# A change to a kernel

A Trainium2 kernel in Tile for eight cores. Each change is traced through the code before it is run; then its result is given, and at the end why.

## The inputs

From the reference program:

~~~python
D_MODEL = 1024
BATCH = 1
SEQ = 256
DEPTH = 2
RET_HEADS = 4
RET_DK = 64
RET_DV = 128
FOX_HEADS = 4
FOX_DH = 64
MEM_HEADS = 4
MEM_DH = 64
MEM_LEN = 256
D_MIX = RET_HEADS * RET_DV + FOX_HEADS * FOX_DH + MEM_HEADS * MEM_DH
RET_CHUNK = 128
Q_BLOCK = 128
D_FF = 2752
N_EXPERTS = 8
TOP_K = 2
ROPE_BASE = 10000.0
EPS = 1e-6
N_DENSE = (DEPTH + 1) // 2
N_MOE = DEPTH // 2
IN_SPLIT = (RET_HEADS * RET_DK, RET_HEADS * RET_DK, RET_HEADS * RET_DV, RET_HEADS * RET_DV,
            FOX_HEADS * FOX_DH, FOX_HEADS * FOX_DH, FOX_HEADS * FOX_DH, FOX_HEADS,
            MEM_HEADS * MEM_DH)
IN_COLS = sum(IN_SPLIT)
kernel_name = "hybrid_retention_fox_memory_moe_trunk"
_drawn_inputs = setup_float32
def setup_float32(seed: int = 0) -> dict:
    key = jax.random.key(0)
    ks = jax.random.split(key, 22)
    f32 = jnp.float32
    def w(k, shape, fan_in):
        return jax.random.normal(k, shape, f32) * (fan_in ** -0.5)
    def gain(k, shape):
        return 1.0 + 0.02 * jax.random.normal(k, shape, f32)
    return {
        "x": jax.random.normal(ks[0], (BATCH, SEQ, D_MODEL), f32),
        "mem": jax.random.normal(ks[1], (BATCH, MEM_LEN, D_MODEL), f32),
        "attn_norm_g": gain(ks[2], (DEPTH, D_MODEL)),
        "w_in": w(ks[3], (DEPTH, D_MODEL, IN_COLS), D_MODEL),
        "forget_bias": jax.random.uniform(ks[4], (DEPTH, FOX_HEADS), f32, minval=1.0, maxval=3.0),
        "fox_q_norm_g": gain(ks[5], (DEPTH, FOX_DH)),
        "fox_k_norm_g": gain(ks[6], (DEPTH, FOX_DH)),
        "mem_q_norm_g": gain(ks[7], (DEPTH, MEM_DH)),
        "mem_k_norm_g": gain(ks[8], (DEPTH, MEM_DH)),
        "mem_norm_g": gain(ks[9], (DEPTH, D_MODEL)),
        "w_mem_kv": w(ks[10], (DEPTH, D_MODEL, 2 * MEM_HEADS * MEM_DH), D_MODEL),
        "out_norm_g": gain(ks[11], (DEPTH, D_MIX)),
        "w_out": w(ks[12], (DEPTH, D_MIX, D_MODEL), D_MIX),
        "ffn_norm_g": gain(ks[13], (DEPTH, D_MODEL)),
        "dense_w_gate": w(ks[14], (N_DENSE, D_MODEL, D_FF), D_MODEL),
        "dense_w_up": w(ks[15], (N_DENSE, D_MODEL, D_FF), D_MODEL),
        "dense_w_down": w(ks[16], (N_DENSE, D_FF, D_MODEL), D_FF),
        "router_w": w(ks[17], (N_MOE, D_MODEL, N_EXPERTS), D_MODEL),
        "expert_w_gate": w(ks[18], (N_MOE, N_EXPERTS, D_MODEL, D_FF), D_MODEL),
        "expert_w_up": w(ks[19], (N_MOE, N_EXPERTS, D_MODEL, D_FF), D_MODEL),
        "expert_w_down": w(ks[20], (N_MOE, N_EXPERTS, D_FF, D_MODEL), D_FF),
    }
def setup_float32(seed=0):
    import zlib
    import numpy as np
    out = dict(_drawn_inputs(seed))
    spreads = {}
    factors = {'fox_k_norm_g': 4.857, 'mem_k_norm_g': 2.827}
    for name, (base, spread) in spreads.items():
        noise = np.random.default_rng([zlib.crc32(name.encode()), seed]).standard_normal(out[name].shape)
        drawn = base * np.exp(spread * noise) if base else spread * noise
        out[name] = __import__('jax').numpy.asarray(drawn.astype(out[name].dtype))
    for name, factor in factors.items():
        out[name] = (out[name] * factor).astype(out[name].dtype)
    return out
def setup_inputs():
    return {k: jnp.asarray(v).astype(jnp.bfloat16) for k, v in setup_float32(0).items()}
~~~

## The kernel

This version passes the check below.

~~~python
import math
import ml_dtypes
import numpy as np
import concourse.bass as bass
from concourse import mybir
ALL = ("core_a", "core_b", "hbm")
F32 = mybir.dt.float32
BF = mybir.dt.bfloat16
F16 = mybir.dt.float16
U32 = mybir.dt.uint32
AF = mybir.ActivationFunctionType
ALU = mybir.AluOpType
AX = mybir.AxisListType
EPS = 1e-6
P = 128
DFF = 2752
FS = DFF // 8
def input_shard_spec():
    return {
        "w_out": (None, None, ALL),
        "ffn_norm_g": (None, ALL),
        "dense_w_gate": (None, None, ALL),
        "dense_w_up": (None, None, ALL),
        "dense_w_down": (None, ALL, None),
        "expert_w_gate": (None, ALL, None, None),
        "expert_w_up": (None, ALL, None, None),
        "expert_w_down": (None, ALL, None, None),
    }
def _tables():
    f32 = np.zeros((8, P, 1024), np.float32)
    bf = np.zeros((8, P, 256 + 512 + 128 + 128 + 8), np.float32)
    half = 32
    inv = 10000.0 ** (-np.arange(half, dtype=np.float64) / half)
    for c in range(8):
        h, b = c // 2, c % 2
        lg = math.log(1.0 - 2.0 ** (-5.0 - h))
        q = b * P + np.arange(P)
        for blk in range(2):
            k = blk * P + np.arange(P)
            d = q[None, :] - k[:, None]
            f32[c, :, blk * P:(blk + 1) * P] = np.where(d >= 0, np.exp(lg * np.maximum(d, 0)), 0.0) / 8.0
        for off, pos in ((256, np.arange(256)), (768, q)):
            n = len(pos)
            ang = inv[:, None] * pos[None, :]
            f32[c, 0:32, off:off + n] = np.cos(ang)
            f32[c, 32:64, off:off + n] = np.cos(ang)
            f32[c, 0:32, off + n:off + 2 * n] = np.sin(ang)
            f32[c, 32:64, off + n:off + 2 * n] = -np.sin(ang)
        kk = np.arange(256)
        bf[c, :, 0:256] = np.where(kk[None, :] <= q[:, None], 0.0, -1e30)
        for jb in range(2):
            j = jb * P + np.arange(P)
            bf[c, :, 256 + jb * 256:512 + jb * 256] = (j[:, None] <= kk[None, :])
        bf[c, :, 768:896] = np.eye(P)
        bd = np.zeros((P, P))
        bd[:64, :64] = 1
        bd[64:, 64:] = 1
        bf[c, :, 896:1024] = bd
        bf[c, :, 1024] = c
    return f32, bf.astype(ml_dtypes.bfloat16)
def kernel(tc, ins, outs):
    nc = tc.nc
    pe, act, dve, pool = nc.tensor, nc.scalar, nc.vector, nc.gpsimd
    pid = nc.partition_id()
    hd = pid // 2
    b128 = (pid % 2) * P
    f32t, bft = _tables()
    ft_d = nc.inline_tensor(f32t, name="tabf")
    bt_d = nc.inline_tensor(bft, name="tabb")
    with tc.sbuf_pool(name="w", bufs=1) as wp, tc.sbuf_pool(name="s", bufs=1) as sp, \
            tc.sbuf_pool(name="t", bufs=2) as tp, \
            tc.sbuf_pool(name="u", bufs=1) as up, tc.sbuf_pool(name="a", bufs=1) as ap, tc.psum_pool(name="ps", bufs=8) as pp:
        cnt = [0]
        scope = ["g"]
        uoff = [10272 + 2048]
        aoff = [0]
        uid = [0]
        def U(shape, dt=BF, off=None):
            uid[0] += 1
            n = int(np.prod(shape[1:])) * (4 if dt == F32 else 2)
            o = uoff[0] if off is None else off
            if off is None:
                uoff[0] += (n + 31) // 32 * 32
            return up.tile(shape, dt, name=f"u{uid[0]}", offset=o)
        def enter(name, off=0):
            scope[0] = name
            cnt[0] = 0
            aoff[0] = off
        def W(shape, dt=BF, name=None):
            uid[0] += 1
            return wp.tile(shape, dt, name=name or f"w{uid[0]}")
        def S(shape, dt=F32):
            cnt[0] += 1
            if scope[0] == "g":
                return sp.tile(shape, dt, name=f"{scope[0]}{cnt[0]}")
            n = int(np.prod(shape[1:])) * (4 if dt in (F32, U32) else 2)
            o = aoff[0]
            aoff[0] += (n + 31) // 32 * 32
            return ap.tile(shape, dt, name=f"{scope[0]}{cnt[0]}", offset=o)
        def T(shape, dt=F32, tag="t"):
            return tp.tile(shape, dt, name=tag, bufs=1 if tag in ("junk", "fln", "nln", "mln", "mf", "xln", "oln") else 2)
        def PS(shape=None, dt=F32):
            return pp.tile(shape or [P, 512], dt, name="ps")
        x = ins["x"]
        xrow = U([P, 2, 1024])
        act.dma_start(out=xrow[:], in_=x[0].rearrange("(b p) d -> p b d", p=P))
        ft = W([P, 1024], F32)
        bt = W([P, 1032])
        act.dma_start(out=bt[:], in_=bt_d[bass.ds(pid, 1)].rearrange("o p n -> p (o n)"))
        vecA = W([8, P])
        pool.dma_start(out=vecA[:], in_=ins["attn_norm_g"][0].rearrange("(k p) -> k p", p=P))
        xsl = W([P, 2, P])
        pool.dma_start(out=xsl[:], in_=x[0][:, bass.ds(pid * P, P)].rearrange("(b p) d -> p b d", p=P))
        NV = 16 + 2 + 1 + 2 + 2 + 4
        vec = W([NV, P])
        V_MEM, V_FFN, V_ATT1, V_OR, V_OX, V_A, V_B = 0, 16, 18, 19, 21, 23, 25
        for l in range(2):
            pool.dma_start(out=vec[V_OR + l:V_OR + l + 1, :], in_=ins["out_norm_g"][l:l + 1, bass.ds(hd * P, P)])
            pool.dma_start(out=vec[V_OX + l:V_OX + l + 1, 0:64], in_=ins["out_norm_g"][l:l + 1, bass.ds(hd * 64 + 512, 64)])
            pool.dma_start(out=vec[V_OX + l:V_OX + l + 1, 64:128], in_=ins["out_norm_g"][l:l + 1, bass.ds(hd * 64 + 768, 64)])
        pool.dma_start(out=vec[V_A:V_A + 2, 0:64], in_=ins["mem_q_norm_g"][:, :])
        pool.dma_start(out=vec[V_A:V_A + 2, 64:128], in_=ins["fox_q_norm_g"][:, :])
        pool.dma_start(out=vec[V_B:V_B + 2, 0:64], in_=ins["mem_k_norm_g"][:, :])
        pool.dma_start(out=vec[V_B:V_B + 2, 64:128], in_=ins["fox_k_norm_g"][:, :])
        pool.dma_start(out=vec[V_MEM:V_MEM + 16, :], in_=ins["mem_norm_g"].rearrange("l (k p) -> (l k) p", p=P))
        pool.dma_start(out=vec[V_FFN:V_FFN + 2, :], in_=ins["ffn_norm_g"][:, :])
        pool.dma_start(out=vec[V_ATT1:V_ATT1 + 1, :], in_=ins["attn_norm_g"][1:2, bass.ds(pid * P, P)])
        fbr = W([1, 2])
        for l in range(2):
            pool.dma_start(out=fbr[0:1, l:l + 1], in_=ins["forget_bias"][l:l + 1, bass.ds(hd, 1)])
        act.dma_start(out=ft[:], in_=ft_d[bass.ds(pid, 1)].rearrange("o p n -> p (o n)"))
        wa, wv, wmem, wo = [], [], [], []
        def load_win(l):
            a = U([P, 8, 448], off=0)
            v = U([P, 8, 193], off=7168)
            src = ins["w_in"][l]
            def ld(dst, off, n):
                nc.sync.dma_start(out=dst, in_=src[:, bass.ds(off, n)].rearrange("(k p) c -> p k c", p=P))
            ld(a[:, :, 0:64], hd * 64 + 256, 64)
            ld(a[:, :, 64:128], hd * 64 + 1792, 64)
            ld(a[:, :, 128:192], hd * 64, 64)
            ld(a[:, :, 192:256], hd * 64 + 1536, 64)
            ld(a[:, :, 256:320], hd * 64 + 2308, 64)
            ld(v[:, :, 0:128], hd * 128 + 512, 128)
            ld(v[:, :, 128:192], hd * 64 + 2048, 64)
            ld(v[:, :, 192:193], hd + 2304, 1)
            ld(a[:, :, 320:448], hd * 128 + 1024, 128)
            wa.append(a)
            wv.append(v)
        memrow = U([P, 2, 1024])
        def load_wmem(l):
            m = W([P, 8, 128])
            src = ins["w_mem_kv"][l]
            for o in range(2):
                nc.sync.dma_start(out=m[:, :, o * 64:o * 64 + 64],
                                  in_=src[:, bass.ds(hd * 64 + o * 256, 64)].rearrange("(k p) c -> p k c", p=P))
            wmem.append(m)
        def load_wo(l):
            o = U([P, 8, P], off=10272)
            nc.sync.dma_start(out=o[:, 0:4, :], in_=ins["w_out"][l, 0:512].rearrange("(k p) d -> p k d", p=P))
            for i in range(2):
                nc.sync.dma_start(out=o[i * 64:i * 64 + 64, 4:8, :],
                                  in_=ins["w_out"][l, 512 + i * 256:768 + i * 256].rearrange("(k p) d -> p k d", p=64))
            wo.append(o)
        load_win(0)
        nc.sync.dma_start(out=memrow[:], in_=ins["mem"][0].rearrange("(b p) d -> p b d", p=P))
        load_wmem(0)
        load_wo(0)
        dg, du, dd = U([P, 8, FS]), U([P, 8, FS]), U([P, 3, 1024])
        nc.sync.dma_start(out=dg[:], in_=ins["dense_w_gate"][0].rearrange("(k p) f -> p k f", p=P))
        nc.sync.dma_start(out=du[:], in_=ins["dense_w_up"][0].rearrange("(k p) f -> p k f", p=P))
        nc.sync.dma_start(out=dd[:, 0:2, :], in_=ins["dense_w_down"][0, 0:256].rearrange("(k p) d -> p k d", p=P))
        nc.sync.dma_start(out=dd[0:88, 2, :], in_=ins["dense_w_down"][0, 256:344])
        rw = W([P, 8, 9])
        nc.sync.dma_start(out=rw[:, :, 0:8], in_=ins["router_w"][0].rearrange("(k p) e -> p k e", p=P))
        nc.sync.dma_start(out=rw[:, :, 8:9], in_=ins["router_w"][0][:, bass.ds(pid, 1)].rearrange("(k p) e -> p k e", p=P))
        eg, eu = W([P, 8, DFF]), W([P, 8, DFF])
        load_wmem(1)
        for k in range(0, 8, 2):
            for dst, nm in ((eg, "expert_w_gate"), (eu, "expert_w_up")):
                nc.sync.dma_start(out=dst[:, k:k + 2, :], in_=ins[nm][0, 0, k * P:(k + 2) * P].rearrange("(k p) f -> p k f", p=P))
        ident, bdiag = bt[:, 768:896], bt[:, 896:1024]
        onesf = W([P, P], F32)
        dve.memset(onesf[:], 1.0)
        onesb = W([P, P])
        dve.memset(onesb[:], 1.0)
        identf = W([P, P], F32)
        identh = W([P, P], F16)
        dve.tensor_copy(identh[:], ident)
        act.preload_act_table_set("natural_log_exp_and_others")
        dve.tensor_copy(identf[:], ident)
        def mm(out, lhsT, rhs, start=True, stop=True):
            pe.matmul(out, lhsT=lhsT, rhs=rhs, start=start, stop=stop)
        def rsqrt(out, in_, scale, bias, tag):
            act.activation(out, in_, AF.Ln, scale=scale, bias=bias)
            act.activation(out, out, AF.Exp, scale=-0.5)
        epsc = W([P, 1], F32)
        dve.memset(epsc[:], EPS)
        ybuf = [S([P, 8, 2, P], F16)] * 2
        xbuf = [S([P, 8, 256], F16) for _ in range(2)]
        xbuf.append(xbuf[0])
        pbuf = [S([8, 256], F32) for _ in range(3)]
        rsbuf = [S([P, 8, 256], F16)] * 2
        fin = ybuf[0][:].bitcast(BF)
        shared = [t[:] for t in ybuf[:1] + xbuf[:2] + pbuf + rsbuf[:1]]
        groups = [list(range(8))]
        with tc.collective(replica_groups=groups, shared_outs=shared, sems=11) as cc:
            sems = iter(cc.sems)
            def gather(dst, src, pat):
                s = next(sems)
                inc = cc.remote_dma_broadcast_einops(dst, src, remote_sem=s, repeat=pat)
                cc.wait_inc(s, inc, acquire=[dst])
            def a2a(dst, src):
                s = next(sems)
                inc = cc.remote_dma_broadcast_einops(dst, src, remote_sem=s, rearrange="R p S f -> S p R f")
                cc.wait_inc(s, inc, acquire=[dst])
            pv = PS([P, 8], BF)
            pe.transpose(pv[:], vecA[:], ident[0:8, 0:8])
            gA = S([P, 8])
            dve.tensor_copy(gA[:], pv[:])
            ssq = S([P, 2])
            junk = T([P, 1024], BF, tag="junk")
            act.activation(junk[:], xrow[:, 0, :], AF.Square, accum_out=ssq[:, 0:1])
            junk = T([P, 1024], BF, tag="junk")
            act.activation(junk[:], xrow[:, 1, :], AF.Square, accum_out=ssq[:, 1:2])
            part0 = S([1, 256])
            pr = PS()
            for b in range(2):
                mm(pr[0:1, b * P:(b + 1) * P], ssq[:, b:b + 1], identf[:])
            dve.tensor_copy(part0[:], pr[0:1, 0:256])
            xg0 = U([P, 8, 256], F16)
            for k2 in range(2):
                pt = PS([P, 4, 2, P], BF)
                for k in range(4):
                    for b in range(2):
                        pe.transpose(pt[:, k, b, :], xrow[:, b, (k2 * 4 + k) * P:(k2 * 4 + k + 1) * P], ident)
                for k in range(4):
                    kk = k2 * 4 + k
                    if k % 2 == 0:
                        act.activation(xg0[:, kk, :], pt[:, k].rearrange("p b t -> p (b t)"), AF.Copy, scale=gA[:, kk:kk + 1])
                    else:
                        dve.tensor_scalar(xg0[:, kk, :], pt[:, k].rearrange("p b t -> p (b t)"), gA[:, kk:kk + 1], None, ALU.mult)
            pv2 = PS([P, 64], BF)
            pe.transpose(pv2[:, 0:NV], vec[:], ident[0:NV, 0:NV])
            vc = S([P, NV])
            dve.tensor_copy(vc[:], pv2[:, 0:NV])
            gg = S([P, 2])
            dve.scalar_tensor_tensor(gg[:], vc[:, V_A:V_A + 2], 0.125, vc[:, V_B:V_B + 2], ALU.mult, ALU.mult)
            fbf = S([1, 2])
            dve.tensor_copy(fbf[:], fbr[:])
            pfb = PS()
            mm(pfb[:, 0:2], onesf[0:1, :], fbf[:])
            fb = S([P, 2])
            dve.tensor_copy(fb[:], pfb[:, 0:2])
            px = PS([P, 2, P], BF)
            for b in range(2):
                pe.transpose(px[:, b, :], xsl[:, b, :], ident)
            xres = S([P, 256])
            dve.tensor_copy(xres[:], px[:].rearrange("p b t -> p (b t)"))
            memg = [U([P, 8, 256], F16), U([P, 8, 256], F16, off=12320)]
            mssq = S([P, 2])
            for b in range(2):
                junk = T([P, 1024], BF, tag="junk")
                act.activation(junk[:], memrow[:, b, :], AF.Square, accum_out=mssq[:, b:b + 1])
            rmem = S([P, 2])
            rsqrt(rmem[:], mssq[:], 1.0 / 1024, epsc[:], "rm")
            pr = PS()
            for b in range(2):
                mb = T([P, 64], F32, tag="mb")
                dve.tensor_scalar(mb[:], onesf[:, 0:64], mssq[:, b:b + 1], None, ALU.mult)
                mm(pr[0:64, b * P:(b + 1) * P], mb[:], identf[:])
            epsm = S([64, 256], BF)
            dve.tensor_scalar(epsm[:], pr[0:64, 0:256], EPS / 16, 64 * EPS * EPS, ALU.mult, ALU.add)
            for k2 in range(2):
                pt = PS([P, 4, 2, P], BF)
                for k in range(4):
                    for b in range(2):
                        pe.transpose(pt[:, k, b, :], memrow[:, b, (k2 * 4 + k) * P:(k2 * 4 + k + 1) * P], ident)
                for l in range(2):
                    for k in range(4):
                        kk = k2 * 4 + k
                        g = vc[:, V_MEM + l * 8 + kk:V_MEM + l * 8 + kk + 1]
                        if (k + l) % 2 == 0:
                            act.activation(memg[l][:, kk, :], pt[:, k].rearrange("p b t -> p (b t)"), AF.Copy, scale=g)
                        else:
                            dve.tensor_scalar(memg[l][:, kk, :], pt[:, k].rearrange("p b t -> p (b t)"), g, None, ALU.mult)
            def mem_kv(l):
                enter(f"kv{l}", 24576)
                pk = PS()
                for k in range(8):
                    mm(pk[0:64, 0:256], wmem[l][:, k, 0:64], memg[l][:, k, :], k == 0, k == 7)
                sq = T([64, 256], BF, tag="msq")
                act.activation(sq[:], pk[0:64, 0:256], AF.Square)
                pn = PS()
                mm(pn[0:64, 0:256], onesb[0:64, 0:64], sq[:], True, False)
                mm(pn[0:64, 0:256], ident[0:64, 0:64], epsm[:], False, True)
                f = T([64, 256], F32, tag="mf")
                rsqrt(f[:], pn[0:64, 0:256], 1.0 / 64, 0.0, "mln")
                mk = W([64, 256], F16)
                dve.tensor_tensor(mk[:], pk[0:64, 0:256], f[:], ALU.mult)
                pvv = PS([P, 2, 64])
                for b in range(2):
                    for k in range(8):
                        mm(pvv[:, b, :], memg[l][:, k, b * P:(b + 1) * P], wmem[l][:, k, 64:128], k == 0, k == 7)
                mv = W([P, 2, 64], F16)
                for b in range(2):
                    dve.tensor_scalar(mv[:, b, :], pvv[:, b, :], rmem[:, b:b + 1], None, ALU.mult)
                return mk, mv
            def norms(part, K):
                pr = PS()
                mm(pr[:, 0:256], onesf[0:K, :], part[0:K, :])
                mm(pr[:, 256:384], onesf[0:K, :], part[0:K, bass.ds(b128, P)])
                for b in range(2):
                    mm(pr[:, 384 + b:385 + b], part[0:K, b * P:(b + 1) * P], onesf[0:K, 0:1])
                R = S([P, 386])
                rsqrt(R[:], pr[:, 0:386], 1.0 / 1024, epsc[:], "nln")
                ev = S([P, 384], BF)
                dve.tensor_scalar(ev[:], pr[:, 0:384], EPS / 16, 64 * EPS * EPS, ALU.mult, ALU.add)
                return R, ev
            def attention(l, xg, part, K, mk, mv):
                enter("att")
                R, ev = norms(part, K)
                a, v = wa[l], wv[l]
                qs = bass.ds(b128, P)
                pk = PS()
                for k in range(8):
                    mm(pk[:, 0:256], a[:, k, 0:128], xg[:, k, :], k == 0, k == 7)
                pq = PS()
                for k in range(8):
                    mm(pq[:, 0:128], a[:, k, 128:256], xg[:, k, qs], k == 0, k == 7)
                pm = PS()
                for k in range(8):
                    mm(pm[0:64, 0:128], a[:, k, 256:320], xg[:, k, qs], k == 0, k == 7)
                pvv = PS([P, 2, 256])
                for b in range(2):
                    for k in range(8):
                        mm(pvv[:, b, 0:193], xg[:, k, b * P:(b + 1) * P], v[:, k, :], k == 0, k == 7)
                pg = PS()
                for k in range(8):
                    mm(pg[:, 0:128], a[:, k, 320:448], xg[:, k, qs], k == 0, k == 7)
                sqk = S([P, 256], BF)
                act.activation(sqk[:], pk[:, 0:256], AF.Square)
                sqq = S([P, 128], BF)
                act.activation(sqq[:], pq[:, 0:128], AF.Square)
                sqm = S([64, 128], BF)
                act.activation(sqm[:], pm[0:64, 0:128], AF.Square)
                pn = PS()
                mm(pn[:, 0:256], bdiag, sqk[:], True, False)
                mm(pn[:, 0:256], ident, ev[:, 0:256], False, True)
                mm(pn[:, 256:384], bdiag, sqq[:], True, False)
                mm(pn[:, 256:384], ident, ev[:, 256:384], False, True)
                mm(pn[0:64, 384:512], onesb[0:64, 0:64], sqm[:], True, False)
                mm(pn[0:64, 384:512], ident[0:64, 0:64], ev[0:64, 256:384], False, True)
                f = S([P, 384])
                rsqrt(f[:], pn[:, 0:384], 1.0 / 64, 0.0, "fln")
                fm = S([64, 128])
                rsqrt(fm[:], pn[0:64, 384:512], 1.0 / 64, 0.0, "fmln")
                fkT = S([P, 256], F16)
                dve.tensor_tensor(fkT[64:128, :], pk[64:128, 0:256], f[64:128, 0:256], ALU.mult)
                fqT = S([P, 128], F16)
                dve.scalar_tensor_tensor(fqT[64:128, :], pq[64:128, 0:128], gg[64:128, l:l + 1], f[64:128, 256:384], ALU.mult, ALU.mult)
                mqT = S([64, 128], F16)
                dve.scalar_tensor_tensor(mqT[:], pm[0:64, 0:128], gg[0:64, l:l + 1], fm[:], ALU.mult, ALU.mult)
                z = S([P, 2])
                dve.scalar_tensor_tensor(z[:], pvv[:, :, 192], 1.0, R[:, 384:386], ALU.mult, ALU.mult)
                dve.tensor_scalar(z[:], z[:], fb[:, l:l + 1], None, ALU.add)
                nz = S([P, 2])
                dve.tensor_scalar(nz[:], z[:], -1.0, None, ALU.mult)
                az = S([P, 2])
                dve.tensor_tensor(az[:], z[:], nz[:], ALU.max)
                ez = S([P, 2])
                act.activation(ez[:], az[:], AF.Exp, scale=-1.0)
                lz = S([P, 2])
                act.activation(lz[:], ez[:], AF.Ln, bias=1.0)
                nl = S([P, 2])
                dve.scalar_tensor_tensor(nl[:], nz[:], 0.0, lz[:], ALU.max, ALU.add)
                nlh = S([P, 2, 2], F16)
                dve.tensor_copy(nlh[:, 0, :], nl[:])
                dve.tensor_tensor(nlh[:, 1, :], nl[:], nlh[:, 0, :], ALU.subtract)
                nlf = S([P, 4])
                dve.tensor_copy(nlf[:], nlh[:].rearrange("p a b -> p (a b)"))
                nb = S([P, 4, P], F16)
                for i in range(4):
                    dve.tensor_scalar(nb[:, i, :], onesb[:], nlf[:, i:i + 1], None, ALU.mult)
                vs = S([P, 2, 192], F16)
                for b in range(2):
                    act.activation(vs[:, b, :], pvv[:, b, 0:192], AF.Copy, scale=R[:, 384 + b:385 + b])
                pS = PS()
                pS2 = PS()
                mm(pS2[:, 0:256], mqT[:], mk[:])
                mm(pS[:, 0:256], ident, bt[:, 0:256], True, False)
                for i in range(4):
                    mm(pS[:, 0:256], nb[:, i, :], bt[:, 256 + (i % 2) * 256:512 + (i % 2) * 256], False, False)
                mm(pS[:, 0:256], fqT[64:128, :], fkT[64:128, :], False, True)
                nm = S([P, 2])
                dve.tensor_reduce(nm[:, 1:2], pS2[:, 0:256], AX.X, ALU.max, negate=True)
                dve.tensor_reduce(nm[:, 0:1], pS[:, 0:256], AX.X, ALU.max, negate=True)
                pr_ = S([P, 2, 256], F16)
                for i, ps_ in ((1, pS2), (0, pS)):
                    act.activation(pr_[:, i, :], ps_[:, 0:256], AF.Exp, bias=nm[:, i:i + 1])
                ck, sk, cq, sq_ = S([64, 256]), S([64, 256]), S([64, 128]), S([64, 128])
                pool.tensor_tensor(ck[:], ft[0:64, 256:512], R[0:64, 0:256], ALU.mult)
                pool.tensor_tensor(sk[:], ft[0:64, 512:768], R[0:64, 0:256], ALU.mult)
                pool.tensor_tensor(cq[:], ft[0:64, 768:896], R[0:64, 256:384], ALU.mult)
                pool.tensor_tensor(sq_[:], ft[0:64, 896:1024], R[0:64, 256:384], ALU.mult)
                def rope(ps, n, c, s):
                    t1, t2 = S([64, n]), S([64, n])
                    o = S([64, n], F16)
                    dve.tensor_tensor(t1[:], ps[0:64, 0:n], c[:], ALU.mult)
                    dve.tensor_tensor(t2[0:32, :], ps[32:64, 0:n], s[32:64, :], ALU.mult)
                    dve.tensor_tensor(t2[32:64, :], ps[0:32, 0:n], s[0:32, :], ALU.mult)
                    dve.tensor_tensor(o[:], t1[:], t2[:], ALU.add)
                    return o
                rk = rope(pk, 256, ck, sk)
                rq = rope(pq, 128, cq, sq_)
                pR = PS()
                for b in range(2):
                    mm(pR[:, b * P:(b + 1) * P], rk[:, b * P:(b + 1) * P], rq[:])
                pret = S([P, 256], F16)
                dve.tensor_tensor(pret[:], pR[:, 0:256], ft[:, 0:256], ALU.mult)
                pT = PS([P, 4, P], F16)
                for i in range(4):
                    pe.transpose(pT[:, i, :], pr_[:, i // 2, (i % 2) * P:(i % 2 + 1) * P], identh[:])
                prT = S([P, 4, P], F16)
                dve.tensor_copy(prT[:], pT[:])
                po = PS()
                for b in range(2):
                    mm(po[:, 0:128], vs[:, b, 0:128], pret[:, b * P:(b + 1) * P], b == 0, b == 1)
                px = PS()
                for b in range(2):
                    mm(px[0:64, 0:128], vs[:, b, 128:192], prT[:, b, :], b == 0, b == 1)
                for b in range(2):
                    mm(px[64:128, 0:128], mv[:, b, :], prT[:, 2 + b, :], b == 0, b == 1)
                for b in range(2):
                    mm(px[0:64, 128:256], onesb[:, 0:64], prT[:, b, :], b == 0, b == 1)
                for b in range(2):
                    mm(px[64:128, 128:256], onesb[:, 0:64], prT[:, 2 + b, :], b == 0, b == 1)
                gz = S([P, 128])
                dve.tensor_tensor(gz[:], pg[:, 0:128], R[:, 256:384], ALU.mult)
                ge = S([P, 128])
                act.activation(ge[:], gz[:], AF.Exp, scale=-1.0)
                dve.tensor_scalar(ge[:], ge[:], 1.0, None, ALU.add)
                gr = S([P, 128])
                dve.reciprocal(gr[:], ge[:])
                gs = S([P, 128])
                dve.scalar_tensor_tensor(gs[:], gz[:], vc[:, V_OR + l:V_OR + l + 1], gr[:], ALU.mult, ALU.mult)
                sqo = S([P, 2, 128], BF)
                act.activation(sqo[:, 0, :], po[:, 0:128], AF.Square)
                pno = PS()
                mm(pno[:, 0:128], onesb[:], sqo[:, 0, :])
                ro = S([P, 128])
                rsqrt(ro[:], pno[:, 0:128], 1.0 / 128, epsc[:], "oln")
                go = S([P, 128])
                dve.tensor_tensor(go[:], ro[:], gs[:], ALU.mult)
                mine = S([P, 2, 128], F16)
                dve.tensor_tensor(mine[:, 0, :], po[:, 0:128], go[:], ALU.mult)
                act.activation(sqo[:, 1, :], px[:, 0:128], AF.Square)
                lsq = S([P, 128], BF)
                act.activation(lsq[:], px[:, 128:256], AF.Square, scale=math.sqrt(64 * EPS))
                pnx = PS()
                mm(pnx[:, 0:128], bdiag, sqo[:, 1, :], True, False)
                mm(pnx[:, 0:128], ident, lsq[:], False, True)
                rx = S([P, 128])
                rsqrt(rx[:], pnx[:, 0:128], 1.0 / 64, 0.0, "xln")
                dve.scalar_tensor_tensor(mine[:, 1, :], px[:, 0:128], vc[:, V_OX + l:V_OX + l + 1], rx[:], ALU.mult, ALU.mult)
                return mine
            def push_x(i, ps, xres, gcol):
                enter(f"px", 24576)
                rg = S([P, 256])
                pool.tensor_scalar(rg[:], xres[:], gcol, None, ALU.mult)
                xg = S([P, 256], F16)
                dve.scalar_tensor_tensor(xg[:], ps, gcol, rg[:], ALU.mult, ALU.add)
                gather(xbuf[i][:], xg[:], "R p f -> S p R f")
                xn = W([P, 256], F32)
                dve.tensor_tensor(xn[:], ps, xres[:], ALU.add)
                sq = S([P, 256], BF)
                act.activation(sq[:], xn[:], AF.Square)
                pp_ = PS()
                mm(pp_[0:1, 0:256], onesb[:, 0:1], sq[:])
                pt = S([1, 256])
                act.activation(pt[:], pp_[0:1, 0:256], AF.Copy)
                gather(pbuf[i][:], pt[:], "R p f -> S (R p) f")
                return xn
            def out_proj(l, mine):
                gather(ybuf[l][:], mine[:], "R p a f -> S p R a f")
                ps = PS()
                o = ps[:, 0:256].rearrange("p (b t) -> p b t", b=2)
                yb = ybuf[l]
                for h in range(4):
                    mm(o, wo[l][:, h, :], yb[:, 2 * h:2 * h + 2, 0, :], h == 0, False)
                    mm(o, wo[l][:, 4 + h, :], yb[:, 2 * h:2 * h + 2, 1, :], False, h == 3)
                return ps[:, 0:256]
            def ffn(i, xg, wg, wu, wd, F, R, R2):
                enter(f"f{i}", 4096 if i else 0)
                nt = (F + P - 1) // P
                aT = S([P, nt, 256], F16)
                act.preload_act_table_set("silu_and_others")
                for t in range(nt):
                    n = min(P, F - t * P)
                    pg = PS([P, 2, 256])
                    for j, w in enumerate((wg, wu)):
                        for k in range(8):
                            mm(pg[0:n, j, :], w[:, k, t * P:t * P + n], xg[:, k, :], k == 0, k == 7)
                    g1 = T([P, 256], F32, tag="g1")
                    dve.tensor_tensor(g1[0:n], pg[0:n, 0, :], R[0:n], ALU.mult)
                    s1 = g1
                    act.activation(s1[0:n], g1[0:n], AF.Silu)
                    u1 = T([P, 256], F32, tag="u1")
                    dve.tensor_tensor(u1[0:n], pg[0:n, 1, :], R2[0:n], ALU.mult)
                    dve.tensor_tensor(aT[0:n, t, :], s1[0:n], u1[0:n], ALU.mult)
                act.preload_act_table_set("natural_log_exp_and_others")
                m8 = S([P, 8, 256], F16)
                for m2 in range(4):
                    pd = PS([P, 2, 256])
                    for j in range(2):
                        for t in range(nt):
                            n = min(P, F - t * P)
                            mm(pd[:, j, :], wd[t][0:n, (m2 * 2 + j) * P:(m2 * 2 + j + 1) * P], aT[0:n, t, :], t == 0, t == nt - 1)
                    if m2 % 2 == 0:
                        act.activation(m8[:, m2 * 2:m2 * 2 + 2, :], pd[:], AF.Copy)
                    else:
                        dve.tensor_copy(m8[:, m2 * 2:m2 * 2 + 2, :], pd[:])
                a2a(rsbuf[i][:], m8[:])
                ps = PS()
                for r in range(8):
                    mm(ps[:, 0:256], ident, rsbuf[i][:, r, :], r == 0, r == 7)
                return ps[:, 0:256]
            enter("z")
            mk0, mv0 = mem_kv(0)
            mine = attention(0, xg0, part0, 1, mk0, mv0)
            ps = out_proj(0, mine)
            xres = push_x(0, ps, xres, vc[:, V_FFN:V_FFN + 1])
            mk1, mv1 = mem_kv(1)
            enter("fn", 22528)
            R, _ = norms(pbuf[0], 8)
            ps = ffn(0, xbuf[0], dg, du, [dd[:, t, :] for t in range(3)], FS, R[:, 0:256], R[:, 0:256])
            xres = push_x(1, ps, xres, vc[:, V_ATT1:V_ATT1 + 1])
            load_win(1)
            load_wo(1)
            mine = attention(1, xbuf[1], pbuf[1], 8, mk1, mv1)
            ps = out_proj(1, mine)
            xres = push_x(2, ps, xres, vc[:, V_FFN + 1:V_FFN + 2])
            enter("fn", 22528)
            R, _ = norms(pbuf[2], 8)
            ed = [None] * 22
            for i in range(22):
                t = (i + 6) % 22
                e = U([P, 1024], off=t * 2048)
                n = min(P, DFF - t * P)
                nc.sync.dma_start(out=e[0:n, :], in_=ins["expert_w_down"][0, 0, t * P:t * P + n])
                ed[t] = e[:]
            enter("mo")
            pl = PS([P, 2, 16])
            for b in range(2):
                for k in range(8):
                    mm(pl[:, b, 0:9], xbuf[2][:, k, b * P:(b + 1) * P], rw[:, k, :], k == 0, k == 7)
            lg = S([P, 2, 16])
            mx = S([P, 2, 8])
            ix = S([P, 2, 8], U32)
            for b in range(2):
                dve.tensor_scalar(lg[:, b, 0:9], pl[:, b, 0:9], R[:, 384 + b:385 + b], None, ALU.mult)
                dve.max_with_indices(mx[:, b, :], ix[:, b, :], lg[:, b, 0:8])
            ixf = S([P, 2, 2])
            dve.tensor_copy(ixf[:], ix[:, :, 0:2])
            pidc = S([P, 1])
            dve.tensor_copy(pidc[:], bt[:, 1024:1025])
            eq = S([P, 2, 2])
            dve.tensor_scalar(eq[:], ixf[:], pidc[:], None, ALU.is_equal)
            sel = S([P, 2])
            dve.tensor_tensor(sel[:], eq[:, :, 0], eq[:, :, 1], ALU.add)
            dl = S([P, 2, 2])
            dve.tensor_tensor(dl[:, :, 0], lg[:, :, 8], mx[:, :, 0], ALU.subtract)
            dve.tensor_tensor(dl[:, :, 1], mx[:, :, 1], mx[:, :, 0], ALU.subtract)
            dve.tensor_scalar(dl[:], dl[:], 0.0, None, ALU.min)
            el = S([P, 2, 2])
            act.activation(el[:], dl[:], AF.Exp)
            den = S([P, 2])
            dve.tensor_scalar(den[:], el[:, :, 1], 1.0, None, ALU.add)
            dve.reciprocal(den[:], den[:])
            wc = S([P, 2])
            dve.tensor_tensor(wc[:], el[:, :, 0], den[:], ALU.mult)
            dve.tensor_tensor(wc[:], wc[:], sel[:], ALU.mult)
            pw = PS()
            for b in range(2):
                wb = S([P, P])
                dve.tensor_scalar(wb[:], onesf[:], wc[:, b:b + 1], None, ALU.mult)
                mm(pw[:, b * P:(b + 1) * P], wb[:], identf[:])
            R2 = S([P, 256])
            dve.tensor_tensor(R2[:], pw[:, 0:256], R[:, 0:256], ALU.mult)
            ps = ffn(1, xbuf[2], eg, eu, ed, DFF, R[:, 0:256], R2[:])
            xn = S([P, 256])
            dve.tensor_tensor(xn[:], ps, xres[:], ALU.add)
            pf = PS()
            for b in range(2):
                pe.transpose(pf[:, b * P:(b + 1) * P], xn[:, b * P:(b + 1) * P], identf[:])
            fo = S([P, 2, P], BF)
            dve.tensor_copy(fo[:], pf[:, 0:256].rearrange("p (b d) -> p b d", b=2))
            gather(fin, fo[:], "R p b d -> S p R b d")
            for b in range(2):
                eng = nc.sync if b == 0 else act
                eng.dma_start(out=outs[0][0, b * P:(b + 1) * P].rearrange("p (r d) -> p r d", r=8), in_=fin[:, :, b, :])
~~~

## The check

Each version is built for the chip and then run in the instruction-level simulator with its race detector on. The run must end, and the outputs must be finite and agree with the reference within bounds. A version can fail by a data race, a semaphore race, a deadlock, NaN or inf, wrong values, a read of memory that it has not written, or a refusal by the build. The simulator fills memory that was never written with NaN and refuses most reads of bytes that still belong to an earlier tile. Tile gives a tile its slot at its first write; tiles of one tag take their slots in the order in which the code first writes them, while other ready work may be reordered; a deadlock over slots is found when the kernel is built.

## Change 1, to the kernel above

~~~diff
--- before.py
+++ after.py
@@ -18,7 +18,6 @@
 def input_shard_spec():
     return {
         "w_out": (None, None, ALL),
-        "ffn_norm_g": (None, ALL),
         "dense_w_gate": (None, None, ALL),
         "dense_w_up": (None, None, ALL),
         "dense_w_down": (None, ALL, None),
@@ -28,7 +27,7 @@
     }
 def _tables():
     f32 = np.zeros((8, P, 1024), np.float32)
-    bf = np.zeros((8, P, 256 + 512 + 128 + 128 + 8), np.float32)
+    bf = np.zeros((8, P, 256 + 512 + 128 + 128 + 8 + 256), np.float32)
     half = 32
     inv = 10000.0 ** (-np.arange(half, dtype=np.float64) / half)
     for c in range(8):
@@ -57,6 +56,7 @@
         bd[64:, 64:] = 1
         bf[c, :, 896:1024] = bd
         bf[c, :, 1024] = c
+        bf[c, :, 1032:1288] = 1 + np.arange(256)
     return f32, bf.astype(ml_dtypes.bfloat16)
 def kernel(tc, ins, outs):
     nc = tc.nc
@@ -89,13 +89,14 @@
         def W(shape, dt=BF, name=None):
             uid[0] += 1
             return wp.tile(shape, dt, name=name or f"w{uid[0]}")
-        def S(shape, dt=F32):
+        def S(shape, dt=F32, off=None):
             cnt[0] += 1
             if scope[0] == "g":
                 return sp.tile(shape, dt, name=f"{scope[0]}{cnt[0]}")
             n = int(np.prod(shape[1:])) * (4 if dt in (F32, U32) else 2)
-            o = aoff[0]
-            aoff[0] += (n + 31) // 32 * 32
+            o = aoff[0] if off is None else off
+            if off is None:
+                aoff[0] += (n + 31) // 32 * 32
             return ap.tile(shape, dt, name=f"{scope[0]}{cnt[0]}", offset=o)
         def T(shape, dt=F32, tag="t"):
             return tp.tile(shape, dt, name=tag, bufs=1 if tag in ("junk", "fln", "nln", "mln", "mf", "xln", "oln") else 2)
@@ -105,7 +106,7 @@
         xrow = U([P, 2, 1024])
         act.dma_start(out=xrow[:], in_=x[0].rearrange("(b p) d -> p b d", p=P))
         ft = W([P, 1024], F32)
-        bt = W([P, 1032])
+        bt = W([P, 1288])
         act.dma_start(out=bt[:], in_=bt_d[bass.ds(pid, 1)].rearrange("o p n -> p (o n)"))
         vecA = W([8, P])
         pool.dma_start(out=vecA[:], in_=ins["attn_norm_g"][0].rearrange("(k p) -> k p", p=P))
@@ -123,7 +124,7 @@
         pool.dma_start(out=vec[V_B:V_B + 2, 0:64], in_=ins["mem_k_norm_g"][:, :])
         pool.dma_start(out=vec[V_B:V_B + 2, 64:128], in_=ins["fox_k_norm_g"][:, :])
         pool.dma_start(out=vec[V_MEM:V_MEM + 16, :], in_=ins["mem_norm_g"].rearrange("l (k p) -> (l k) p", p=P))
-        pool.dma_start(out=vec[V_FFN:V_FFN + 2, :], in_=ins["ffn_norm_g"][:, :])
+        pool.dma_start(out=vec[V_FFN:V_FFN + 2, :], in_=ins["ffn_norm_g"][:, bass.ds(pid * P, P)])
         pool.dma_start(out=vec[V_ATT1:V_ATT1 + 1, :], in_=ins["attn_norm_g"][1:2, bass.ds(pid * P, P)])
         fbr = W([1, 2])
         for l in range(2):
@@ -171,14 +172,17 @@
         nc.sync.dma_start(out=du[:], in_=ins["dense_w_up"][0].rearrange("(k p) f -> p k f", p=P))
         nc.sync.dma_start(out=dd[:, 0:2, :], in_=ins["dense_w_down"][0, 0:256].rearrange("(k p) d -> p k d", p=P))
         nc.sync.dma_start(out=dd[0:88, 2, :], in_=ins["dense_w_down"][0, 256:344])
-        rw = W([P, 8, 9])
-        nc.sync.dma_start(out=rw[:, :, 0:8], in_=ins["router_w"][0].rearrange("(k p) e -> p k e", p=P))
-        nc.sync.dma_start(out=rw[:, :, 8:9], in_=ins["router_w"][0][:, bass.ds(pid, 1)].rearrange("(k p) e -> p k e", p=P))
-        eg, eu = W([P, 8, DFF]), W([P, 8, DFF])
+        rw = W([P, 8])
+        nc.sync.dma_start(out=rw[:], in_=ins["router_w"][0][bass.ds(pid * P, P)])
+        vecM = W([8, P])
+        nc.sync.dma_start(out=vecM[:], in_=ins["ffn_norm_g"][1].rearrange("(k p) -> k p", p=P))
+        eg, eu = W([P, 8, 22 * P]), W([P, 8, 22 * P])
         load_wmem(1)
+        for dst in (eg, eu):
+            pool.memset(dst[:, :, DFF:22 * P], 0.0)
         for k in range(0, 8, 2):
             for dst, nm in ((eg, "expert_w_gate"), (eu, "expert_w_up")):
-                nc.sync.dma_start(out=dst[:, k:k + 2, :], in_=ins[nm][0, 0, k * P:(k + 2) * P].rearrange("(k p) f -> p k f", p=P))
+                nc.sync.dma_start(out=dst[:, k:k + 2, 0:DFF], in_=ins[nm][0, 0, k * P:(k + 2) * P].rearrange("(k p) f -> p k f", p=P))
         ident, bdiag = bt[:, 768:896], bt[:, 896:1024]
         onesf = W([P, P], F32)
         dve.memset(onesf[:], 1.0)
@@ -197,12 +201,13 @@
         epsc = W([P, 1], F32)
         dve.memset(epsc[:], EPS)
         ybuf = [S([P, 8, 2, P], F16)] * 2
-        xbuf = [S([P, 8, 256], F16) for _ in range(2)]
+        xbuf = [S([P, 8, 256], F16)] * 2
         xbuf.append(xbuf[0])
-        pbuf = [S([8, 256], F32) for _ in range(3)]
+        lbuf = S([P, 8, 18], F32)
+        pbuf = [S([8, 256], F32) for _ in range(2)]
         rsbuf = [S([P, 8, 256], F16)] * 2
         fin = ybuf[0][:].bitcast(BF)
-        shared = [t[:] for t in ybuf[:1] + xbuf[:2] + pbuf + rsbuf[:1]]
+        shared = [t[:] for t in ybuf[:1] + xbuf[:1] + pbuf[:2] + [lbuf] + rsbuf[:1]]
         groups = [list(range(8))]
         with tc.collective(replica_groups=groups, shared_outs=shared, sems=11) as cc:
             sems = iter(cc.sems)
@@ -537,64 +542,178 @@
             xres = push_x(1, ps, xres, vc[:, V_ATT1:V_ATT1 + 1])
             load_win(1)
             load_wo(1)
-            mine = attention(1, xbuf[1], pbuf[1], 8, mk1, mv1)
-            ps = out_proj(1, mine)
-            xres = push_x(2, ps, xres, vc[:, V_FFN + 1:V_FFN + 2])
-            enter("fn", 22528)
-            R, _ = norms(pbuf[2], 8)
             ed = [None] * 22
             for i in range(22):
                 t = (i + 6) % 22
                 e = U([P, 1024], off=t * 2048)
+                if t == 21:
+                    pool.memset(e[64:128, :], 0.0)
                 n = min(P, DFF - t * P)
                 nc.sync.dma_start(out=e[0:n, :], in_=ins["expert_w_down"][0, 0, t * P:t * P + n])
                 ed[t] = e[:]
+            enter("l1")
+            rwg = W([P, 8], F32)
+            dve.tensor_scalar(rwg[:], rw[:], vc[:, V_FFN + 1:V_FFN + 2], None, ALU.mult)
+            pidc = W([P, 1], F32)
+            dve.tensor_copy(pidc[:], bt[:, 1024:1025])
+            pv = PS([P, 8], BF)
+            pe.transpose(pv[:], vecM[:], ident[0:8, 0:8])
+            gM = W([P, 8], F32)
+            dve.tensor_copy(gM[:], pv[:])
+            px = PS()
+            for b in range(2):
+                pe.transpose(px[:, b * P:(b + 1) * P], xres[:, b * P:(b + 1) * P], identf[:])
+            moe_x = W([P, 2, P], F32)
+            dve.tensor_copy(moe_x[:], px[:, 0:256].rearrange("p (b d) -> p b d", b=2))
+            mine = attention(1, xbuf[1], pbuf[1], 8, mk1, mv1)
+            gather(ybuf[1][:], mine[:], "R p a f -> S p R a f")
+            xrow1 = moe_x
+            yb = ybuf[1]
+            pr = PS([P, 2, P])
+            for b in range(2):
+                for h in range(4):
+                    mm(pr[:, b, :], yb[:, 2 * h + b, 0, :], wo[1][:, h, :], h == 0, False)
+                    mm(pr[:, b, :], yb[:, 2 * h + b, 1, :], wo[1][:, 4 + h, :], False, h == 3)
+            pt = PS()
+            o = pt[:, 0:256].rearrange("p (b t) -> p b t", b=2)
+            for h in range(4):
+                mm(o, wo[1][:, h, :], yb[:, 2 * h:2 * h + 2, 0, :], h == 0, False)
+                mm(o, wo[1][:, 4 + h, :], yb[:, 2 * h:2 * h + 2, 1, :], False, h == 3)
+            xout = W([P, 2, P], F32)
+            dve.tensor_tensor(xout[:], pr[:], xrow1[:], ALU.add)
+            xr = S([P, 2, P], F16)
+            act.activation(xr[:], xout[:], AF.Copy)
+            gather(xbuf[2][:], xr[:].rearrange("p b d -> p (b d)"), "R p f -> S p R f")
+            xT = S([P, 256])
+            dve.tensor_tensor(xT[:], pt[:, 0:256], xres[:], ALU.add)
+            lp = S([P, 2, 9])
+            pl = PS([P, 2, 8])
+            for b in range(2):
+                mm(pl[:, b, :], xT[:, b * P:(b + 1) * P], rwg[:])
+                jk = S([P, P], BF)
+                act.activation(jk[:], xout[:, b, :], AF.Square, accum_out=lp[:, b, 8:9])
+            dve.tensor_copy(lp[:, :, 0:8], pl[:])
+            gather(lbuf[:], lp[:].rearrange("p b f -> p (b f)"), "R p f -> S p R f")
+            zer = W([P, 512])
+            pool.memset(zer[:], 0.0)
+            gu = [PS([P, 2, 256]) for _ in range(4)]
+            for g in gu:
+                mm(g[:].rearrange("p a b -> p (a b)"), ident, zer[:])
             enter("mo")
-            pl = PS([P, 2, 16])
-            for b in range(2):
-                for k in range(8):
-                    mm(pl[:, b, 0:9], xbuf[2][:, k, b * P:(b + 1) * P], rw[:, k, :], k == 0, k == 7)
-            lg = S([P, 2, 16])
+            xall = xbuf[2][:].rearrange("p r (b d) -> p r b d", b=2)
+            ls = S([P, 2, 9])
+            dve.tensor_reduce(ls[:].rearrange("p b f -> p (b f)"), lbuf[:].rearrange("p r f -> p f r"), AX.X, ALU.add)
+            rr = S([P, 2])
+            rsqrt(rr[:], ls[:, :, 8], 1.0 / 1024, epsc[:], "rr")
             mx = S([P, 2, 8])
             ix = S([P, 2, 8], U32)
             for b in range(2):
-                dve.tensor_scalar(lg[:, b, 0:9], pl[:, b, 0:9], R[:, 384 + b:385 + b], None, ALU.mult)
-                dve.max_with_indices(mx[:, b, :], ix[:, b, :], lg[:, b, 0:8])
-            ixf = S([P, 2, 2])
-            dve.tensor_copy(ixf[:], ix[:, :, 0:2])
-            pidc = S([P, 1])
-            dve.tensor_copy(pidc[:], bt[:, 1024:1025])
+                dve.max_with_indices(mx[:, b, :], ix[:, b, :], ls[:, b, 0:8])
             eq = S([P, 2, 2])
-            dve.tensor_scalar(eq[:], ixf[:], pidc[:], None, ALU.is_equal)
-            sel = S([P, 2])
+            dve.tensor_scalar(eq[:], ix[:, :, 0:2], pidc[:], None, ALU.is_equal)
+            sel = S([P, 2], BF)
             dve.tensor_tensor(sel[:], eq[:, :, 0], eq[:, :, 1], ALU.add)
-            dl = S([P, 2, 2])
-            dve.tensor_tensor(dl[:, :, 0], lg[:, :, 8], mx[:, :, 0], ALU.subtract)
-            dve.tensor_tensor(dl[:, :, 1], mx[:, :, 1], mx[:, :, 0], ALU.subtract)
-            dve.tensor_scalar(dl[:], dl[:], 0.0, None, ALU.min)
-            el = S([P, 2, 2])
-            act.activation(el[:], dl[:], AF.Exp)
-            den = S([P, 2])
-            dve.tensor_scalar(den[:], el[:, :, 1], 1.0, None, ALU.add)
-            dve.reciprocal(den[:], den[:])
+            pc = PS([P, 4])
+            tri = bt[:, 256:768].rearrange("p (j k) -> p j k", j=2)
+            mm(pc[:, 0:1], tri[:, 0, 0:P], sel[:, 0:1])
+            mm(pc[:, 1:2], tri[:, 0, P:256], sel[:, 0:1], True, False)
+            mm(pc[:, 1:2], tri[:, 1, P:256], sel[:, 1:2], False, True)
+            mm(pc[:, 2:3], onesb[:], sel[:, 0:1], True, False)
+            mm(pc[:, 2:3], onesb[:], sel[:, 1:2], False, True)
+            ne = S([P, 1], mybir.dt.int32)
+            dve.tensor_scalar(ne[:], pc[:, 2:3], 1.0, None, ALU.max)
+            regs = {}
+            for eng in (pe, act, dve):
+                n = eng.value_load(ne[0:1, 0:1], min_val=1, max_val=256)
+                regs[eng] = eng.shape_register(0)
+                eng.move_shape([regs[eng]], [[(1, n)]])
+            def dyn(eng, a):
+                return a.shape_from_register(regs[eng])
+            pos = S([P, 2])
+            dve.tensor_tensor(pos[:], pc[:, 0:2], sel[:], ALU.mult)
+            Pr = S([P, 2, 256], BF)
+            for b in range(2):
+                dve.tensor_scalar(Pr[:, b, :], bt[:, 1032:1288], pos[:, b:b + 1], rr[:, b:b + 1], ALU.is_equal, ALU.mult)
+            yT = S([P, 8, 256], F16)
+            pool.memset(yT[:], 0.0)
+            hgo = aoff[0]
+            hg = S([P, 8, 256], BF)
+            for k2 in range(4):
+                ph = PS([P, 2, 256])
+                for j in range(2):
+                    k = k2 * 2 + j
+                    for b in range(2):
+                        mm(dyn(pe, ph[:, j, :]), xall[:, k, b, :], dyn(pe, Pr[:, b, :]), b == 0, b == 1)
+                    if j == 0:
+                        act.activation(dyn(act, hg[:, k, :]), dyn(act, ph[:, j, :]), AF.Copy, scale=gM[:, k:k + 1])
+                    else:
+                        dve.tensor_scalar(dyn(dve, hg[:, k, :]), dyn(dve, ph[:, j, :]), gM[:, k:k + 1], None, ALU.mult)
+            act.preload_act_table_set("silu_and_others")
+            dl = S([P, 2])
+            dve.tensor_tensor(dl[:], mx[:, :, 1], mx[:, :, 0], ALU.subtract)
+            dve.tensor_tensor(dl[:], dl[:], rr[:], ALU.mult)
+            wt = S([P, 2, 2])
+            act.activation(wt[:, :, 0], dl[:], AF.Sigmoid, scale=-1.0)
+            act.activation(wt[:, :, 1], dl[:], AF.Sigmoid)
+            dve.tensor_tensor(wt[:], wt[:], eq[:], ALU.mult)
             wc = S([P, 2])
-            dve.tensor_tensor(wc[:], el[:, :, 0], den[:], ALU.mult)
-            dve.tensor_tensor(wc[:], wc[:], sel[:], ALU.mult)
-            pw = PS()
-            for b in range(2):
-                wb = S([P, P])
-                dve.tensor_scalar(wb[:], onesf[:], wc[:, b:b + 1], None, ALU.mult)
-                mm(pw[:, b * P:(b + 1) * P], wb[:], identf[:])
-            R2 = S([P, 256])
-            dve.tensor_tensor(R2[:], pw[:, 0:256], R[:, 0:256], ALU.mult)
-            ps = ffn(1, xbuf[2], eg, eu, ed, DFF, R[:, 0:256], R2[:])
-            xn = S([P, 256])
-            dve.tensor_tensor(xn[:], ps, xres[:], ALU.add)
-            pf = PS()
-            for b in range(2):
-                pe.transpose(pf[:, b * P:(b + 1) * P], xn[:, b * P:(b + 1) * P], identf[:])
+            dve.tensor_tensor(wc[:], wt[:, :, 0], wt[:, :, 1], ALU.add)
+            Pw = S([P, 2, 256], F16)
+            for b in range(2):
+                dve.tensor_scalar(Pw[:, b, :], bt[:, 1032:1288], pos[:, b:b + 1], wc[:, b:b + 1], ALU.is_equal, ALU.mult)
+            PwT = S([P, 2, 256], F16)
+            aT = S([P, 22, 256], BF)
+            for t2 in range(11):
+                pg, pu = gu[t2 % 2], gu[2 + t2 % 2]
+                for j in range(2):
+                    t = t2 * 2 + j
+                    for ps, w in ((pg, eg), (pu, eu)):
+                        for k in range(8):
+                            mm(dyn(pe, ps[:, j, :]), w[:, k, t * P:(t + 1) * P], dyn(pe, hg[:, k, :]), k == 0, k == 7)
+                s1 = T([P, 2, 256], F16, tag="s2")
+                act.activation(s1[:], pg[:], AF.Silu)
+                dve.tensor_tensor(aT[:, 2 * t2:2 * t2 + 2, :], s1[:], pu[:], ALU.mult)
+                if t2 == 1:
+                    pw = PS([P, 2, 256], F16)
+                    for sb in range(2):
+                        for b in range(2):
+                            pe.transpose(pw[:, sb, b * P:(b + 1) * P], Pw[:, b, sb * P:(sb + 1) * P], identh[:])
+                    act.activation(PwT[:], pw[:], AF.Copy)
+            yr = S([P, 2, 1024], F16)
+            for h in range(2):
+                pT = PS([P, 4, P], F16), PS([P, 4, P], F16)
+                for m2 in range(2):
+                    pd = PS([P, 2, 256])
+                    for j in range(2):
+                        m = h * 4 + m2 * 2 + j
+                        for t in range(22):
+                            mm(dyn(pe, pd[:, j, :]), ed[t][:, m * P:(m + 1) * P], dyn(pe, aT[:, t, :]), t == 0, t == 21)
+                        if j == 0:
+                            act.activation(dyn(act, yT[:, m, :]), dyn(act, pd[:, j, :]), AF.Copy)
+                        else:
+                            dve.tensor_copy(dyn(dve, yT[:, m, :]), dyn(dve, pd[:, j, :]))
+                    for j in range(2):
+                        m = m2 * 2 + j
+                        for sb in range(2):
+                            pe.transpose(pT[sb][:, m, :], yT[:, h * 4 + m, sb * P:(sb + 1) * P], identh[:])
+                act.activation(yr[:, 0, h * 512:(h + 1) * 512], pT[0][:].rearrange("p m d -> p (m d)"), AF.Copy)
+                dve.tensor_copy(yr[:, 1, h * 512:(h + 1) * 512], pT[1][:].rearrange("p m d -> p (m d)"))
+            m8 = S([P, 8, 2, P], F16, off=hgo)
+            for h in range(2):
+                for b in range(2):
+                    po = PS()
+                    for sb in range(2):
+                        mm(po[:], PwT[:, sb, b * P:(b + 1) * P], yr[:, sb, h * 512:(h + 1) * 512], sb == 0, sb == 1)
+                    if b == 0:
+                        act.activation(m8[:, h * 4:h * 4 + 4, b, :], po[:].rearrange("p (m d) -> p m d", m=4), AF.Copy)
+                    else:
+                        dve.tensor_copy(m8[:, h * 4:h * 4 + 4, b, :], po[:].rearrange("p (m d) -> p m d", m=4))
+            a2a(rsbuf[1][:], m8[:].rearrange("p s b d -> p s (b d)"))
+            ps = PS([P, 2, P])
+            for r in range(8):
+                mm(ps[:].rearrange("p b d -> p (b d)"), ident, rsbuf[1][:, r, :], r == 0, r == 7)
             fo = S([P, 2, P], BF)
-            dve.tensor_copy(fo[:], pf[:, 0:256].rearrange("p (b d) -> p b d", b=2))
+            dve.tensor_tensor(fo[:], ps[:], xout[:], ALU.add)
             gather(fin, fo[:], "R p b d -> S p R b d")
             for b in range(2):
                 eng = nc.sync if b == 0 else act
~~~

### Trace

1. The hunks, in order.
   - `ffn_norm_g` is unsharded; the `vec` load slices by `pid * P`.
   - `bf`/`bt` grow to 1288 columns holding 1..256.
   - `S` takes `off`.
   - `rw` is [P,8]; `vecM` is new; `eg`/`eu` are padded to 2816 columns with zeros.
   - `xbuf` is one buffer under three names; `lbuf` is new; `pbuf` has two entries.
   - The `ed` loads move ahead of `attention(1)`, with a memset on t = 21.
   - `push_x(2)`, the third `norms` and `ffn(1)` go. A row-major projection, a router over `lbuf` and a token-compacted expert with register shapes come in.

2. Semaphores: layer 0 takes ybuf, xbuf, pbuf and a2a (4). `push_x(1)` takes 2 (6), ybuf 7, xbuf 8, lbuf 9, a2a 10, fin 11. `sems=11` is met exactly, one use each.

3. Can the `xbuf[1]` gather land on a core still reading `xbuf[0]`? `push_x(1)` sends `xg`, which needs `ps`, hence `rsbuf` from all eight cores. Each core's `m8` depends on every `aT`, hence on every gate and up matmul reading `xbuf[0]`. Closed by the a2a wait.

   The `xbuf[2]` gather sends `xr`, which depends on `pr`, hence on all eight `mine`. `mine` depends on `pk`, `pq`, `pm`, `pvv` and `pg`, which are all the `xbuf[1]` readers. Closed by the ybuf wait.

   `fin` over `ybuf` follows a2a(1). Each core's `m8` needs `lbuf` (through `pt`) and `xbuf` (through `pr`), so its `yb` reads are over.

4. The moved `ed` loads. `U` offsets: `a` 0..7168, `v` 7168..10256, `wo` 10272..12320. Loads run t = 6..21, then 0..5.
   - t = 6 covers 12288..14336 and shares 32 bytes with `wo[1]`; t = 0..5 cover `a`, `v` and `wo`.
   - Their layer-1 readers come later in the code. Does this lock up? The first write of e6 waits for the release of `wo[1]`, whose readers need only attention(1) and its gather; nothing there reads an `e` tile, so there is no cycle.
   - Could e0 take bytes before the layer-1 `a`? Both need `wa[0]` released, and `load_win(1)` is earlier in the code. e6 needs everything `load_wo(1)` needs and more. Blocked loads may be passed by ready work.
   - t = 21 at 43008..45056 overlaps only `memg[0]`, long dead, so the Pool memset does not hold up the later `ck`/`sk` work.

5. SBUF space in bytes.
   - `w`: ft 4096, bt 2592, vecA 256, xsl 512, vec 256, fbr 32, wmem 4096, rw 32, vecM 256, eg+eu 90112, ones/ident 1536, epsc 32, mk+mv 1536, two xn 2048, rwg/pidc/gM 96, moe_x/xout/zer 3072: 110560.
   - `s`: 4096+4096+576+2048+4096+2912 = 17824.
   - `t`: junk 2048, mb 512, msq 1024, mf 1024, g1, u1, s2 2048 each: 10752.
   - `u`: 45856. `a`: `px` ends at 27648, `mo` at 27616.
   - Total 212640. The Trainium skill's SBUF page gives about 208 KiB usable, 212992. It fits, with little margin.

6. Padding. 2752 - 21·128 = 64, so tile 21 has 64 real columns. `pool.memset(dst[:, :, DFF:22 * P], 0.0)` and `e[64:128]` zero the rest; the DMA writes `e[0:64]`. No unwritten weight is read.

7. Dynamic widths. `gu` banks are 2·256·4 = 2048 bytes; a 512-column matmul of `zer` fills them with zeros.
   - At t2 = 0, j = 0, columns 0..n-1 are written, and Silu reads 256. The rest still hold zero, at t2 = 2 and t2 = 10 alike, as only 0..n-1 are rewritten. So `aT` is fully finite.
   - `hg` and `ph` are read only through `dyn`. `yT` is memset before dyn writes, and its transposes read 256 columns.
   - `n` lies in 1..256: `ne` is clamped by max 1.

8. Accumulation bits. j = 1's start clears the bank's bits after j = 0's group is finished; the Trainium skill's PSUM page says the clear leaves data, so j = 0 survives. The groups in `pr`, `pl`, `pc`, `pd` run one after another within a bank. ACT reads j = 0 and DVE j = 1 of one `ph` bank; Tile orders two engines within one bank of a tensor.

9. PSUM slots: `gu` holds four of eight through the loop. `pc`, four `ph` and `pw` use the other four as they are released; each has readers that need no later tile. In the down stage `gu` is free; two `pT` and one or two `pd` fit.

10. Routing values.
    - `lp[:, :, 0:8]` and `lp[:, b, 8:9]` cover all 18 columns before the gather. `ls` sums eight cores' partial logits and squares; `rwg` pairs router rows `pid * P` with the same gain slice.
    - `tri[:, 0, 0:P]`, then the all-ones block plus `tri[:, 1, P:256]`, give inclusive counts; times `sel`, 0 or 1..n. The table's 1..256 is exact in bf16, so slot = pos - 1.
    - `Pr` carries `rr`; `gM` per channel finishes the norm. Weights: sigmoid(-dl) for first, sigmoid(dl) for second, with dl the scaled gap, equal the two-way softmax. `ix` as uint32 is converted by the DVE, and small indices are exact.

11. Layout back. `PwT[slot, sb, token]` against `yr[slot, sb, 512]` gives token rows. `m8[:, s, (b d)]` sends channel slice s to core s. `fo` adds `xout` token-major, and `fin` keeps [p, R, b, d], as the output DMA reads.

    `m8` at `hgo` reuses 4096 bytes of `hg`, whose last reader is t2 = 10; `m8` follows `yr`, which depends on that.

12. Operands. Pool touches only SBUF (`zer`, `yT`, `e`, pads). `pos * pc` and `s1 * pu` each have one PSUM input. Two pointer scalars (`pos` with `rr` or `wc`) are both F32. Transposes keep input dtype: BF `pv`, F32 `px`, F16 `pw` and `pT`. How the builder takes `value_load` on PE and `shape_from_register` is not in the printed lines.

13. Weighing: no fault is met. The riskiest access is the e6/e0..e5 writes over live `wo[1]`, `a`, `v`, closed by their waiting on releases with no cycle; next is the single `xbuf`, closed by the ybuf and a2a waits. The residual doubt is the little margin and the register-shape builder. The forecast is a pass.

Verdict before the run: it passes the check (chance of passing: 75 in 100).

### Result

The version passed the check.

## Why change 1 passed

A near version read memory that it had not written, or went out of bounds:

~~~text
concourse.bass_interp.WorkerFailure: Worker process crashed during simulation: 1 (exit code 1), 2 (exit code 1), 3 (exit code 1), 4 (exit code 1), 5 (exit code 1), 6 (exit code 1), 7 (exit code 1), 8 (exit code 1)
Worker 1 raised RuntimeError: Attempt to read data for psum tensor ps_1210 (id: 69) accessed memory that's potentially conflicting with
- ps_716 (line 104, id: 38)
- ps_848 (line 104, id: 46)
- ps_1055 (line 104, 
~~~

From that version to this one:

~~~diff
--- before.py
+++ after.py
@@ -595,4 +595,9 @@
             dve.tensor_copy(lp[:, :, 0:8], pl[:])
             gather(lbuf[:], lp[:].rearrange("p b f -> p (b f)"), "R p f -> S p R f")
+            zer = W([P, 512])
+            pool.memset(zer[:], 0.0)
+            gu = [PS([P, 2, 256]) for _ in range(4)]
+            for g in gu:
+                mm(g[:].rearrange("p a b -> p (a b)"), ident, zer[:])
             enter("mo")
             xall = xbuf[2][:].rearrange("p r (b d) -> p r b d", b=2)
@@ -660,5 +665,5 @@
             aT = S([P, 22, 256], BF)
             for t2 in range(11):
-                pg, pu = PS([P, 2, 256]), PS([P, 2, 256])
+                pg, pu = gu[t2 % 2], gu[2 + t2 % 2]
                 for j in range(2):
                     t = t2 * 2 + j
~~~

The expert now computes only `n` token columns: `dyn(pe, ps[:, j, :])` writes 0..n-1 of each 256-column half. But `act.activation(s1[:], pg[:], AF.Silu)` and the product with `pu[:]` read all 256.

Here `pg` and `pu` come from `gu`, four tiles whose whole 512 columns (one 2 KiB bank) were written by `mm(g[:].rearrange("p a b -> p (a b)"), ident, zer[:])`. Columns from `n` on therefore belong to the tile being read and hold zero. Later matmuls rewrite only 0..n-1, and a start flag clears written-bits, not data, as the Trainium skill's PSUM page states.

The near version took fresh `PS([P, 2, 256])` pairs at each `t2`. Columns past `n` were never written by that tile and still belonged to earlier users of the slot. The message says so: a read of `ps_1210` potentially conflicts with `ps_716`, `ps_848`, `ps_1055`. The message does not name the variable, but the two versions differ only in where `pg` and `pu` come from, and every other PSUM read stands unchanged in the version that passed, so `ps_1210` is one of these. The deciding rule is the check's own: most reads of bytes that still belong to an earlier tile are refused.

The stale columns would reach only columns of `aT` that `dyn(pe, aT[:, t, :])` never reads, so by the code they would not alter the result on a chip (not run). The other partial-width tiles, `ph`, `hg` and `pd`, are read through `dyn`; `yT` is preset by memset.

The trace in hindsight. The forecast was right. Step 7 decided it: it set the 512-column zero fill of `gu` against the full-width Silu read, which is exactly what separates the two versions. One slip stands in step 12: it writes `pos * pc`, but the line multiplies `pc[:, 0:2]` by `sel[:]` to make `pos`; its conclusion of one PSUM input still holds. The recount agrees: eleven semaphores; 110560 + 17824 + 10752 + 45856 + 27648 = 212640 bytes; `mo` ending at 27616; e6 sharing 32 bytes with `wo[1]`. Step 13 ranked the `ed` writes as riskiest, though the near run broke at the place step 7 had closed. Step 12 rested on builder behaviour that is not printed (`value_load`, `shape_from_register`). The pass settles that the builder accepts these, that the pools fit, and that the moved `ed` loads make no slot cycle.

To carry over. When a change makes matmuls write a register-sized width into PSUM, compare that width with every reader's, and where a reader takes the full tile, find the line that wrote the remaining columns of that same tile.
